# A change to a kernel

A Trainium2 kernel in Tile. Each change is traced through the code before it is run; then its result is given, and at the end why.

## The inputs

From the reference program:

~~~python
D_MODEL = 1024
BATCH = 1
SEQ = 512
DEPTH = 1
DN_HEADS = 8
DN_HEAD_DIM = 128
DN_DIM = DN_HEADS * DN_HEAD_DIM
DN_CHUNK = 64
CONV_WIDTH = 4
SGU_GROUPS = 8
SGU_GROUP_DIM = 128
SGU_DIM = SGU_GROUPS * SGU_GROUP_DIM
SGU_CHUNK = 128
N_GROUPS = 4
EXPERTS_PER_GROUP = 4
N_EXPERTS = N_GROUPS * EXPERTS_PER_GROUP
TOP_K_IN_GROUP = 2
EXPERT_FF = 256
DEEPNORM_ALPHA = (2.0 * DEPTH) ** 0.25
DEEPNORM_BETA = (8.0 * DEPTH) ** -0.25
LN_EPS = 1e-5
NORM_EPS = 1e-6
PROJ_SIZES = (3 * DN_DIM, DN_DIM, DN_HEADS, DN_HEADS, 2 * SGU_DIM, D_MODEL, D_MODEL)
PROJ_DIM = sum(PROJ_SIZES)
kernel_name = "hybrid_deltanet_sgu_hmoe_deepnorm"
_drawn_inputs = setup_inputs
def setup_inputs(seed: int = 0) -> dict:
    key = jax.random.key(seed)
    ks = jax.random.split(key, 24)
    f32 = jnp.float32
    nrm = lambda k, shape, scale: jax.random.normal(k, shape, f32) * scale
    dt = jnp.exp(jax.random.uniform(ks[4], (DEPTH, DN_HEADS), f32,
                                    minval=float(np.log(1e-3)), maxval=float(np.log(1e-1))))
    return {
        "x": nrm(ks[0], (BATCH, SEQ, D_MODEL), 1.0),
        "w_in": nrm(ks[1], (DEPTH, D_MODEL, PROJ_DIM), D_MODEL ** -0.5),
        "conv_w": nrm(ks[2], (DEPTH, CONV_WIDTH, 3 * DN_DIM), CONV_WIDTH ** -0.5),
        "a_log": jnp.log(jax.random.uniform(ks[3], (DEPTH, DN_HEADS), f32, minval=1.0, maxval=16.0)),
        "dt_bias": dt + jnp.log(-jnp.expm1(-dt)),
        "dn_norm_g": 1.0 + nrm(ks[5], (DEPTH, DN_HEAD_DIM), 0.1),
        "w_dn_out": nrm(ks[6], (DEPTH, DN_DIM, D_MODEL), DN_DIM ** -0.5),
        "sgu_ln_g": 1.0 + nrm(ks[7], (DEPTH, SGU_DIM), 0.1),
        "sgu_ln_b": nrm(ks[8], (DEPTH, SGU_DIM), 0.02),
        "spatial_w": nrm(ks[9], (DEPTH, SGU_GROUPS, SGU_CHUNK, SGU_CHUNK), 0.05),
        "spatial_b": 1.0 + nrm(ks[10], (DEPTH, SGU_GROUPS, SGU_CHUNK), 0.1),
        "w_sgu_out": nrm(ks[11], (DEPTH, SGU_DIM, D_MODEL), SGU_DIM ** -0.5),
        "w_out": nrm(ks[12], (DEPTH, D_MODEL, D_MODEL), D_MODEL ** -0.5 * DEEPNORM_BETA),
        "ln1_g": 1.0 + nrm(ks[13], (DEPTH, D_MODEL), 0.1),
        "ln1_b": nrm(ks[14], (DEPTH, D_MODEL), 0.02),
        "router_group_w": nrm(ks[15], (DEPTH, D_MODEL, N_GROUPS), D_MODEL ** -0.5),
        "router_group_b": nrm(ks[16], (DEPTH, N_GROUPS), 0.01),
        "router_expert_w": nrm(ks[17], (DEPTH, D_MODEL, N_EXPERTS), D_MODEL ** -0.5),
        "router_expert_b": nrm(ks[18], (DEPTH, N_EXPERTS), 0.01),
        "expert_w_gate": nrm(ks[19], (DEPTH, N_EXPERTS, D_MODEL, EXPERT_FF), D_MODEL ** -0.5),
        "expert_w_up": nrm(ks[20], (DEPTH, N_EXPERTS, D_MODEL, EXPERT_FF), D_MODEL ** -0.5),
        "expert_w_down": nrm(ks[21], (DEPTH, N_EXPERTS, EXPERT_FF, D_MODEL), EXPERT_FF ** -0.5 * DEEPNORM_BETA),
        "ln2_g": 1.0 + nrm(ks[22], (DEPTH, D_MODEL), 0.1),
        "ln2_b": nrm(ks[23], (DEPTH, D_MODEL), 0.02),
    }
def setup_inputs(seed=0):
    import zlib
    import numpy as np
    out = dict(_drawn_inputs(seed))
    spreads = {}
    factors = {'dn_norm_g': 2.798,
     'sgu_ln_g': 5.025,
     'sgu_ln_b': 45.889,
     'spatial_b': 2.847,
     'router_group_b': 26.886,
     'router_expert_b': 29.559,
     'ln2_b': 2.925}
    for name, (base, spread) in spreads.items():
        noise = np.random.default_rng([zlib.crc32(name.encode()), seed]).standard_normal(out[name].shape)
        drawn = base * np.exp(spread * noise) if base else spread * noise
        out[name] = __import__('jax').numpy.asarray(drawn.astype(out[name].dtype))
    for name, factor in factors.items():
        out[name] = (out[name] * factor).astype(out[name].dtype)
    return out
~~~

## The kernel

This version passes the check below. Parts that the changes do not touch are left out, as marked.

~~~python
import math
from contextlib import ExitStack
import numpy as np
import concourse.bass as bass
import concourse.tile as tile
from concourse import mybir
from concourse._compat import with_exitstack
F32 = mybir.dt.float32
F32R = mybir.dt.float32r
F16 = mybir.dt.float16
BF16 = mybir.dt.bfloat16
I32 = mybir.dt.int32
AF = mybir.ActivationFunctionType
ALU = mybir.AluOpType
AX = mybir.AxisListType
D = 1024
S = 512
NT = 4
H = 8
KT = 8
NE = 16
FF = 256
ALPHA = 2.0 ** 0.25
LN_EPS = 1e-5
NORM_EPS = 1e-6
NEG = -1e30
CAP = 128
NBLK = S // CAP
COLS = {"q": 0, "k": 1024, "v": 2048, "z": 3072, "ab": 4096, "u": 4112, "vs": 5136, "gdn": 6160, "gsgu": 7184}
@with_exitstack
def body(ctx: ExitStack, tc: tile.TileContext, P: dict, out, dbg=None):
    nc = tc.nc
    dbg = dbg or {}
    V, A, G, T, SP = nc.vector, nc.scalar, nc.gpsimd, nc.tensor, nc.sync
    psA = ctx.enter_context(tc.tile_pool(name="psA", bufs=4, space=bass.MemoryType.PSUM))
    psB = ctx.enter_context(tc.tile_pool(name="psB", bufs=4, space=bass.MemoryType.PSUM))
    dram = ctx.enter_context(tc.tile_pool(name="dram", bufs=1, space=bass.MemoryType.DRAM))
    AKB = 196
    CKB = 11.75
    n_all = int((AKB + CKB) * 256)
    first = nc.sbuf_base
    slab = nc.alloc_sbuf_tensor("slab", [128, n_all], F32)
    base = -(-first // 32) * 32
    uid = [0]
    def place(off, n, dt, parts=128):
        uid[0] += 1
        return nc.alloc_sbuf_tensor_at(f"r{uid[0]}", [parts, n], dt, offset=base + off * 4).ap()
    def shaped(ap, shape):
        names = "abcd"[:len(shape)]
        if len(shape) == 1:
            return ap
        return ap.rearrange(f"p ({' '.join(names)}) -> p {' '.join(names)}", **{n: v for n, v in zip(names[1:], shape[1:])})
    def reg(kb, *shape, dt=F32):
        n = int(np.prod(shape))
        o = int(round(kb * 256))
        assert o + n <= n_all, (kb, shape)
        return shaped(place(o, n, dt), shape)
    def regr(kb, *shape):
        return reg(kb, *shape, dt=F32R)
    def both(kb, *shape):
        return reg(kb, *shape), regr(kb, *shape)
    f_ = lambda ap: ap.bitcast(F32)
    def pa():
        t = psA.tile([128, 512], F32, name="pa")
        return t
    def pb():
        t = psB.tile([128, 512], F32, name="pb")
        return t
    def v3(ap, b=128):
        return ap.rearrange("p (a b) -> p a b", b=b)
    coff = [AKB * 256]
    def carve(off, shape, dt, parts=128):
        half = dt in (F16, BF16)
        n = int(np.prod(shape))
        w = (n + 1) // 2 if half else n
        assert off + w <= n_all, (off, shape)
        return shaped(place(off, n, dt, parts), shape), off + -(-w // 8) * 8
    def cst(*shape, dt=F32, parts=128):
        ap, coff[0] = carve(coff[0], shape, dt, parts)
        return ap
    def temps(kb, limit_kb):
        o = [int(kb * 256)]
        def get(*shape, dt=F32, parts=128):
            ap, o[0] = carve(o[0], shape, dt, parts)
            assert o[0] <= limit_kb * 256, (kb, o)
            return ap
        return get
# ... lines 88 to 92 left out
    def bcast(src_ap, n):
        return bass.AP(tensor=src_ap.tensor, offset=src_ap.offset, ap=[[0, 128], [1, n]])
    def brow(al, src_ap, n):
        t = al(n)
        SP.dma_start(t, bcast(src_ap, n))
        return t
    XR = reg(104, NT, D)
    XHI = regr(0, KT, S)
    XLO = regr(16, KT, S)
# ... lines 102 to 106 left out
    K = tc.keep_in_program_order
    WRAW = [32, 40, 48]
    WHI = [56, 64]
    wcnt = [0]
    def split(raw, lo, hi, eng=V, pin=lambda ins: ins):
        pin(A.activation(hi, raw, AF.Copy))
        pin(eng.tensor_tensor(lo, raw, f_(hi), ALU.subtract))
    def wfetch(src):
        i = wcnt[0]
        wcnt[0] += 1
        raw, lo = both(WRAW[i % 3], KT, 256)
        SP.dma_start(raw, src.rearrange("(k p) n -> p k n", p=128))
        return raw, lo, i
    def wload(src, eng=V, fetched=None):
        raw, lo, i = fetched or wfetch(src)
        hi = regr(WHI[i % 2], KT, 256)
        if fetched is None:
            split(raw, lo, hi, eng)
        else:
            for n in range(2):
                ks = slice(n * KT // 2, (n + 1) * KT // 2)
                split(raw[:, ks], lo[:, ks], hi[:, ks], eng, K)
        return hi, lo
    def wcol(name, cch):
        return w_in[:, COLS[name] + cch * 256:COLS[name] + (cch + 1) * 256]
    wab, wabl = both(183, KT, 16)
    wabh = et(KT, 16, dt=F32R)
    SP.dma_start(wab, w_in[:, COLS["ab"]:COLS["ab"] + 16].rearrange("(k p) n -> p k n", p=128))
    w_k0 = wfetch(wcol("k", 0))
# ... lines 136 to 148 left out
    def warm(n):
        p = pb()
        for _ in range(n):
            K(T.matmul(p[:, 0:128], ones, ones, start=True, stop=True))
    warm(8)
    for k in range(KT):
        p = pa()
        for i in range(NT):
# ... lines 157 to 159 left out
    colT = cst(128)
    def mm3(o, lh, ll, rh, rl, first, last, pin=lambda ins: ins):
        pin(T.matmul(o, lh, rh, start=first, stop=False))
        pin(T.matmul(o, lh, rl, start=False, stop=False))
        pin(T.matmul(o, ll, rh, start=False, stop=last))
    def chan_tile(w, j, rh=None, rl=None):
        whi, wlo = w
        p = pa()
        for k in range(KT):
            mm3(p, whi[:, k, j * 128:(j + 1) * 128], wlo[:, k, j * 128:(j + 1) * 128],
                XHI[:, k, :] if rh is None else rh(k), XLO[:, k, :] if rl is None else rl(k),
                k == 0, k == KT - 1)
        return p
    def tok_tile(w, i, lh=None, ll=None):
        whi, wlo = w
        p = pa()
        ts = slice(i * 128, (i + 1) * 128)
        for k in range(KT):
            mm3(p[:, :256], (XHI if lh is None else lh)[:, k, ts], (XLO if ll is None else ll)[:, k, ts],
                whi[:, k, :], wlo[:, k, :], k == 0, k == KT - 1)
        return p[:, :256]
    HC = (H, NT)
    split(wab, wabl, wabh, V, K)
    w_k0 = wload(None, V, w_k0)
    p = pa()
    for k in range(KT):
        mm3(p[:16], wabh[:, k, :], wabl[:, k, :], XHI[:, k, :], XLO[:, k, :], k == 0, k == KT - 1)
    p2 = pb()
    T.transpose(p2[:, :128], rows, ident)
# ... lines 189 to 234 left out
    gcd = dram.tile([32, 128], F32, name="gcd")
    SP.dma_start(gcd, gcT)
    QK = reg(136, NT, H, 128)
    DM = QK
# ... lines 239 to 248 left out
    VT = reg(104, NT, H, 128)
    AT = reg(120, NT, H, 128)
    XM = reg(152, NT, H, 128)
    YM = reg(168, NT, H, 128)
    CONV = [192, 194]
    ccnt = [0]
    def scratch(*shape):
        ccnt[0] += 1
        return reg(CONV[ccnt[0] % 2], *shape)
    def conv_silu(p, n, dst):
        acc = scratch(S)
        wc = lambda j: colT[:, j * 24 + n:j * 24 + n + 1]
        A.activation(acc, p, AF.Copy, scale=wc(3))
        for s in (1, 2, 3):
            V.scalar_tensor_tensor(acc[:, s:], p[:, :S - s], wc(3 - s), acc[:, s:], op0=ALU.mult, op1=ALU.add)
        A.activation(dst, acc, AF.Silu)
# ... lines 265 to 289 left out
    PRD = reg(160, 1024)
    XD = reg(184, 32, 32)
    XDT = reg(188, 32, 32)
    dA = dram.tile([4, 32, 32, 32], F32, name="dA")
    dX = dram.tile([4, 32, 32, 32], F32, name="dX")
    dY = dram.tile([4, 32, 32, 32], F32, name="dY")
# ... lines 296 to 309 left out
    def inv_step(t):
        prd = PRD[:, :t * t].rearrange("p (s j) -> p s j", j=t)
        V.tensor_tensor(prd, XD[:, :t, :t], ADt[:, :t, t:t + 1].to_broadcast([128, t, t]), ALU.mult)
        V.tensor_reduce(XD[:, t, :t], prd.rearrange("p s j -> p j s"), axis=AX.X, op=ALU.add, negate=True)
# ... lines 314 to 382 left out
    SS = reg(184, H, 128)
    QS = reg(188, H, 128)
    KD = reg(192, H, 128)
# ... lines 386 to 433 left out
    Z = reg(152, NT, D)
# ... lines 435 to 441 left out
    def rsqrt(y, t, a):
        n = t.shape[1]
        yi, ti = y.bitcast(I32), t.bitcast(I32)
        V.tensor_scalar(yi, ti, 1, None, op0=ALU.logical_shift_right)
        V.tensor_tensor(yi, magic.to_broadcast([128, n]), yi, ALU.subtract)
        for _ in range(3):
            V.tensor_tensor(a, y, y, ALU.mult)
            V.scalar_tensor_tensor(a, a, -0.5, t, op0=ALU.mult, op1=ALU.mult)
            V.scalar_tensor_tensor(y, a, 1.5, y, op0=ALU.add, op1=ALU.mult)
    OHI = regr(72, NT, H, 128)
    OLO = regr(88, NT, H, 128)
# ... lines 453 to 469 left out
    UG = [both(168 + 2 * gi, S) for gi in range(8)]
# ... lines 471 to 475 left out
    VS = reg(104, NT, D)
# ... lines 477 to 481 left out
    WSR = reg(120, 8, 128)
    WST = reg(124, 8, 128)
    EG = reg(128, 8, 128)
    SP.dma_start(WSR, P["spatial_w"][0].rearrange("g t s -> t g s"))
    G.affine_select(out=WSR, in_=WSR, compare_op=ALU.is_ge, fill=0.0, base=0, pattern=[[0, 8], [-1, 128]],
                    channel_multiplier=1)
    for hh in range(2):
        p = pb()
        for u in range(4):
            T.transpose(p[:, u * 128:(u + 1) * 128], WSR[:, hh * 4 + u], ident)
        A.activation(WST[:, hh * 4:hh * 4 + 4], v3(p), AF.Copy)
    SP.dma_start(EG.rearrange("p a b -> p (a b)"), bcast(P["spatial_b"][0], 1024))
    for hh in range(2):
        p = pb()
        T.matmul(p, ones, WST[:, hh * 4:hh * 4 + 4], start=True, stop=True)
        for u in range(4):
            gi = hh * 4 + u
            V.scalar_tensor_tensor(EG[:, gi], p[:, u * 128:(u + 1) * 128], colT[:, 104 + gi:105 + gi], EG[:, gi],
                                   op0=ALU.mult, op1=ALU.add)
    st, mv = cst(NT, 4, 6), cst(NT, 2)
    lnt, rst, lna, nmr = (cst(NT) for _ in range(4))
    def ln_part(ap, i, n, parts):
        w = D // parts
        V.bn_stats(st[:, i, n], ap[:, n * w:(n + 1) * w])
    def rstd_steps(c):
        yi = rst.bitcast(I32)
        V.tensor_scalar(yi[:, c], lnt.bitcast(I32)[:, c], 1, None, op0=ALU.logical_shift_right)
        V.tensor_tensor(yi[:, c], magic, yi[:, c], ALU.subtract)
        V.tensor_scalar(lnt[:, c], lnt[:, c], -0.5, None, op0=ALU.mult)
        for _ in range(3):
            V.tensor_scalar(lna[:, c], rst[:, c], rst[:, c], lnt[:, c], op0=ALU.mult, op1=ALU.mult)
            V.tensor_scalar(rst[:, c], lna[:, c], 1.5, rst[:, c], op0=ALU.add, op1=ALU.mult)
    def ln_stats(i, parts):
        V.bn_aggr(mv[:, i], st[:, i, 0:parts])
        c = slice(i, i + 1)
        V.tensor_scalar(lnt[:, c], mv[:, i, 1:2], LN_EPS, None, op0=ALU.add)
        rstd_steps(c)
        V.scalar_tensor_tensor(nmr[:, c], mv[:, i, 0:1], -1.0, rst[:, c], op0=ALU.mult, op1=ALU.mult)
    for i in range(NT):
        ln_part(VS[:, i], i, 0, 2)
        ln_part(VS[:, i], i, 1, 2)
        ln_stats(i, 2)
        V.tensor_scalar(VS[:, i], VS[:, i], rst[:, i:i + 1], nmr[:, i:i + 1], op0=ALU.mult, op1=ALU.add)
    GHI = regr(136, 8, S)
    SG = [reg(184, 4, 128), reg(186, 4, 128)]
    for gi in range(8):
        p = pb()
        for i in range(NT):
            T.matmul(p[:, i * 128:(i + 1) * 128], VS[:, i, gi * 128:(gi + 1) * 128], WST[:, gi], start=True, stop=True)
        s_ = SG[gi % 2]
        V.scalar_tensor_tensor(s_, v3(p), colT[:, 96 + gi:97 + gi], EG[:, gi, None, :].to_broadcast([128, 4, 128]),
                               op0=ALU.mult, op1=ALU.add)
        u_, gl_ = UG[gi]
        G.tensor_tensor(u_, u_, s_.rearrange("p a b -> p (a b)"), ALU.mult)
        A.activation(GHI[:, gi], u_, AF.Copy)
        V.tensor_tensor(gl_, u_, f_(GHI[:, gi]), ALU.subtract)
    YHI = regr(104, 8, S)
    YLO = regr(152, 8, S)
    SIG = [reg(184, S), reg(186, S)]
    YT = [reg(188, S), reg(190, S)]
    HT = reg(120, NT, D)
    for i in range(NT):
        SP.dma_start(HT[:, i, :], x_in[:, i, :])
    for cch in range(4):
        cols = slice(cch * 256, (cch + 1) * 256)
        w1 = wload(wcol("gdn", cch))
        for j in range(2):
            p = chan_tile(w1, j)
            A.activation(SIG[j], p, AF.Sigmoid)
        w2 = wload(P["w_dn_out"][0][:, cols])
        for j in range(2):
            p = chan_tile(w2, j, lambda k: OHI[:, :, k], lambda k: OLO[:, :, k])
            V.tensor_tensor(YT[j], p, SIG[j], ALU.mult)
        w3 = wload(wcol("gsgu", cch))
        for j in range(2):
            p = chan_tile(w3, j)
            A.activation(SIG[j], p, AF.Sigmoid)
        w4 = wload(P["w_sgu_out"][0][:, cols])
        for j in range(2):
            n = cch * 2 + j
            p = chan_tile(w4, j, lambda k: GHI[:, k], lambda k: UG[k][1])
            V.tensor_tensor(SIG[j], p, SIG[j], ALU.mult)
            G.tensor_tensor(YT[j], YT[j], SIG[j], ALU.add)
            A.activation(YHI[:, n], YT[j], AF.Copy)
            V.tensor_tensor(YLO[:, n], YT[j], f_(YHI[:, n]), ALU.subtract)
    GR_RAW = [0, 8, 16, 24, 72, 80, 88, 96, 136, 144, 168, 176, 104, 112, 64]
    GR_HI = [56, 32, 40, 48]
    order = []
    for e in range(NE + 1):
        if e < NE:
            order += [(e, 0), (e, 1)]
        if e > 0:
            order.append((e - 1, 2))
    raws, ready = {}, {}
    def eload(n):
        if n >= len(order):
            return
        e, part = order[n]
        kb = GR_RAW[n % len(GR_RAW)]
        if part < 2:
            raw, lo = both(kb, 4, 512)
            ks = slice(part * 512, part * 512 + 512)
            SP.dma_start(raw[:, :, 0:FF], P["expert_w_gate"][0][e][ks].rearrange("(k p) f -> p k f", p=128))
            SP.dma_start(raw[:, :, FF:512], P["expert_w_up"][0][e][ks].rearrange("(k p) f -> p k f", p=128))
        else:
            raw, lo = both(kb, 2, D)
            SP.dma_start(raw, P["expert_w_down"][0][e].rearrange("(k p) d -> p k d", p=128))
        raws[order[n]] = raw, lo
    def esplit(n, eng=None):
        if n >= len(order):
            return
        e, part = order[n]
        raw, lo = raws[order[n]]
        kb = GR_HI[n % len(GR_HI)]
        hi = regr(kb, 4, 512) if part < 2 else regr(kb, 2, D)
        ready[order[n]] = hi, lo
        halves = (slice(0, 2), slice(2, 4)) if part < 2 else (slice(0, 1), slice(1, 2))
        for s in halves:
            K(A.activation(hi[:, s], raw[:, s], AF.Copy))
        def rest(eng):
            for s in halves:
                K(eng.tensor_tensor(lo[:, s], raw[:, s], f_(hi[:, s]), ALU.subtract))
        if eng == "later":
            return rest
        rest(eng or (V if part < 2 or e > 13 else G))
    LNR = reg(184, 2, D)
    def ln_rows(gname, bname, dst):
        SP.dma_start(dst[:, 0], bcast(P[gname][0], D))
        SP.dma_start(dst[:, 1], bcast(P[bname][0], D))
    ln_rows("ln1_g", "ln1_b", LNR)
    wr = reg(192, KT, 20)
    SP.dma_start(wr[:, :, 0:4], P["router_group_w"][0].rearrange("(k p) n -> p k n", p=128))
    SP.dma_start(wr[:, :, 4:20], P["router_expert_w"][0].rearrange("(k p) n -> p k n", p=128))
    late = temps(early[0] / 256, early[1] / 256)
    rb = late(20)
    SP.dma_start(rb[:, 0:4], bcast(P["router_group_b"][0], 4))
    SP.dma_start(rb[:, 4:20], bcast(P["router_expert_b"][0], 16))
    wrs = late(2, 20)
    wrg = cst(KT, 20)
    V.tensor_tensor(wrg, wr, colT[:, 120:128, None].to_broadcast([128, KT, 20]), ALU.mult)
    V.tensor_reduce(wrs[:, 1], wrg.rearrange("p k n -> p n k"), axis=AX.X, op=ALU.add)
    V.tensor_tensor(wrg, wr, colT[:, 112:120, None].to_broadcast([128, KT, 20]), ALU.mult)
    V.tensor_reduce(wrs[:, 0], wrg.rearrange("p k n -> p n k"), axis=AX.X, op=ALU.add)
    p = pb()
    T.matmul(p[:, 0:40], ones, wrs, start=True, stop=True)
    gsb = late(2, 20)
    V.tensor_copy(gsb[:, 0], p[:, 0:20])
    V.tensor_tensor(gsb[:, 1], p[:, 20:40], rb, ALU.add)
    wo = P["w_out"][0]
    wq, po = {}, {}
    def out_half(cch, i, hh):
        whi, wlo = wq[cch]
        if hh == 0:
            po[cch, i] = pa()
        p = po[cch, i][:, 0:256]
        ts = slice(i * 128, (i + 1) * 128)
        for k in range(hh * 4, hh * 4 + 4):
            mm3(p, YHI[:, k, ts], YLO[:, k, ts], whi[:, k], wlo[:, k], k == 0, k == KT - 1,
                *([K] if cch > 1 else []))
        if hh == 1:
            hc = HT[:, i, cch * 256:(cch + 1) * 256]
            V.scalar_tensor_tensor(hc, hc, ALPHA, p, op0=ALU.mult, op1=ALU.add)
            ln_part(HT[:, i], i, cch, 4)
    for cch in range(4):
        wq[cch] = wload(wo[:, cch * 256:(cch + 1) * 256])
        if cch < 2:
            for i in range(NT):
                for hh in range(2):
                    out_half(cch, i, hh)
    for n in range(12):
        eload(n)
    hD = dram.tile([S, D], F32, name="hD")
    lg = late(NT, 20)
# ... lines 655 to 675 left out
    PT = [reg(192 + n, 2, 128) for n in range(4)]
    RO = reg(54, NT, 2, 128, dt=BF16)
    EO, EA, rk2 = cst(NT, 2, 16), cst(NT, 16, dt=BF16), cst(NT, 2)
    TE = late(NT, 2, 2, 16, dt=BF16)
    cmp, ra, rb_, oh2, s16 = rt(5, 4, 4), rt(5, 4), rt(5, 4), rt(2, 5, 4), rt(16)
    def normalize(i, w):
        a, b = HT[:, i, 0:w], HT[:, i, w:D]
        A.activation(b, b, AF.Identity, scale=rst[:, i:i + 1], bias=nmr[:, i:i + 1])
        G.tensor_tensor(b, b, LNR[:, 0, w:D], ALU.mult)
        G.tensor_tensor(b, b, LNR[:, 1, w:D], ALU.add)
        V.scalar_tensor_tensor(a, a, rst[:, i:i + 1], LNR[:, 1, 0:w], op0=ALU.mult, op1=ALU.add)
    ptc, plg, ptl = [0], {}, {}
    def transposes(i, cch):
        p = pb()
        for u in range(2):
            k = cch * 2 + u
            K(T.transpose(p[:, u * 128:(u + 1) * 128], HT[:, i, k * 128:(k + 1) * 128], ident))
        ptl[i, cch] = PT[ptc[0] % 4]
        ptc[0] += 1
        A.activation(ptl[i, cch], v3(p[:, 0:256]), AF.Copy)
    def logits_part(i, cch):
        if cch == 0:
            plg[i] = pa()
        for u in range(2):
            k = cch * 2 + u
            K(T.matmul(plg[i][:20, :128], wrg[:, k, :], ptl[i, cch][:, u], start=k == 0, stop=k == KT - 1))
        if cch == 3:
            A.activation(lgT, plg[i][:20, :128], AF.Copy)
    def rank_one_hot(ro, rk, i):
        for n in range(2):
            V.tensor_scalar(ro[:, i, n], irb, rk[:, i, n:n + 1], None, op0=ALU.is_equal)
# ... lines 707 to 712 left out
        A.activation(lns[:, c], mv[:, i, 1:2], AF.Sqrt, bias=eps1)
        V.tensor_scalar(lnt[:, c], mv[:, i, 1:2], -0.5, -0.5 * LN_EPS, op0=ALU.mult, op1=ALU.add)
        a, b = HT[:, i, 0:w], HT[:, i, w:D]
        V.scalar_tensor_tensor(a, a, mv[:, i, 0:1], LNR[:, 0, 0:w], op0=ALU.subtract, op1=ALU.mult)
        V.reciprocal(rst[:, c], lns[:, c])
        V.tensor_scalar(lna[:, c], rst[:, c], rst[:, c], lnt[:, c], op0=ALU.mult, op1=ALU.mult)
        V.tensor_scalar(rst[:, c], lna[:, c], 1.5, rst[:, c], op0=ALU.add, op1=ALU.mult)
        V.scalar_tensor_tensor(nmr[:, c], mv[:, i, 0:1], -1.0, rst[:, c], op0=ALU.mult, op1=ALU.mult)
        A.activation(b, b, AF.Identity, scale=rst[:, i:i + 1], bias=nmr[:, i:i + 1])
        G.tensor_tensor(b, b, LNR[:, 0, w:D], ALU.mult)
        G.tensor_tensor(b, b, LNR[:, 1, w:D], ALU.add)
        V.scalar_tensor_tensor(a, a, rst[:, i:i + 1], LNR[:, 1, 0:w], op0=ALU.mult, op1=ALU.add)
        stored[i] = SP.dma_start(hD[i * 128:(i + 1) * 128], HT[:, i])
        V.scalar_tensor_tensor(lgb, gsb[:, 0], nmr[:, i:i + 1], gsb[:, 1], op0=ALU.mult, op1=ALU.add)
        V.scalar_tensor_tensor(lg[:, i], plt[:, :20], rst[:, i:i + 1], lgb, op0=ALU.mult, op1=ALU.add)
        gj = lambda ap: ap.rearrange("p (g j) -> p g j", j=4)
        lj = gj(lg[:, i])
        full = [128, 5, 4, 4]
        V.tensor_tensor(cmp, lj[:, :, None, :].to_broadcast(full), lj[:, :, :, None].to_broadcast(full), ALU.is_ge)
        V.tensor_tensor(cmp, cmp, below[:, None].to_broadcast(full), ALU.mult)
        V.tensor_reduce(ra, cmp, axis=AX.X, op=ALU.add)
        V.tensor_reduce(rb_, cmp.rearrange("p g j k -> p g k j"), axis=AX.X, op=ALU.add)
        V.tensor_tensor(ra, ra, rb_, ALU.subtract)
        V.tensor_tensor(oh2, ra[:, None].to_broadcast([128, 2, 5, 4]),
                        places[:, :, None].to_broadcast([128, 2, 5, 4]), ALU.is_le)
        goh = oh2[:, 0, 0, :, None].to_broadcast([128, 4, 4])
        V.tensor_tensor(gj(EA[:, i]), oh2[:, 1, 1:5], goh, ALU.mult)
        V.tensor_tensor(gj(EO[:, i, 0]), oh2[:, 0, 1:5], goh, ALU.mult)
        V.tensor_tensor(EO[:, i, 1], EA[:, i], EO[:, i, 0], ALU.subtract)
    def ranks(i):
        p = pb()
        for m in range(i + 1):
            K(T.matmul(p[:, 0:16], upper_s if m == i else ones_b, EA[:, m], start=m == 0, stop=m == i))
        for n in range(2):
            V.scalar_tensor_tensor(s16, EO[:, i, n], 1.0, p[:, 0:16], op0=ALU.mult, op1=ALU.mult,
                                   accum_out=rk2[:, i, n:n + 1])
        rank_one_hot(RO, rk2, i)
        V.tensor_scalar(TE[:, i, :, 0], EO[:, i], float(128 * i), None, op0=ALU.mult)
        V.tensor_scalar(TE[:, i, :, 1], EO[:, i], pid, None, op0=ALU.mult)
    stored = {}
    for step in """c20a c20b c21a t00 c21b l00 t01 c22a l01 t02 c22b l02 t10 c30a l10 t11 c30b l11 t12 c31a t03 l12
                   c31b l03 t20 c32a f0 t13 l20 t21 c32b l13 l21 t22 c23a f1 t23 l22 r0 c23b l23 t30 c33a f2 l30 t31
                   r1 c33b l31 t32 l32 t33 r2 l33 f3 w8 r3""".split():
        kind, v = step[0], [int(x) for x in step[1:3] if x.isdigit()]
        if kind == "c":
            out_half(v[0], v[1], int(step[3] == "b"))
        else:
            {"t": transposes, "l": logits_part, "f": finish, "r": ranks, "w": warm}[kind](*v)
    eload(12)
    with tc.issue_after(stored[NT - 1].ins):
        eload(13)
    nxt = [2]
    def splits(n=1):
        for _ in range(n):
            esplit(nxt[0])
            nxt[0] += 1
    NL = 12
    sli, idx, gsl = cst(NT, 2, dt=I32), cst(16, dt=I32), cst(16)
    rke = cst(NE - NL, NT)
    rkv = rke.rearrange("p e i -> p i e")
    def rank_tokens(dst, ro):
        p = pb()
        for i in range(NT):
            for n in range(2):
                for m in range(2):
                    K(T.matmul(p[:, 0:16], ro[:, i, n], TE[:, i, n, m], start=i + n + m == 0,
                               stop=i == NT - 1 and n + m == 2))
        V.tensor_copy(dst, p[:, 0:16])
    p = pb()
    for i in range(NT):
        K(T.matmul(p[:, 0:16], ones_b, EA[:, i], start=i == 0, stop=i == NT - 1))
    rank_tokens(idx, RO)
    cmx = rt(1)
    V.tensor_reduce(cmx, p[:, 0:16], axis=AX.X, op=ALU.max)
    cmi = cst(1, dt=I32)
    V.tensor_copy(cmi, cmx)
    XG = [reg(o, D) for o in (184, 188, 192, 160, 164)]
    def gather(e):
        if e < NE:
            return G.indirect_dma_start(out=XG[e % 5], out_offset=None, in_=hD,
                                        in_offset=bass.IndirectOffsetOnAxis(ap=idx[:, e:e + 1], axis=0))
    earlier = esplit(0, "later")
    gather(0)
    second = gather(1)
    gt = cst(NT, 2)
    ge, pg, gm = rt(NT, 4), rt(NT), rt(NT)
    V.tensor_reduce(gm, lg[:, :, 0:4], axis=AX.X, op=ALU.max)
    V.tensor_tensor(ge, lg[:, :, 0:4], gm[:, :, None].to_broadcast([128, NT, 4]), ALU.subtract)
    A.activation(ge, ge, AF.Exp)
    V.tensor_reduce(pg, ge, axis=AX.X, op=ALU.add)
    V.tensor_scalar(pg, pg, ALPHA, None, op0=ALU.mult)
    ml, e2, t1, eid, s32 = rt(NT, 2), rt(NT), rt(NT), cst(NT, 2), rt(NT, 2, 16)
    V.tensor_tensor(s32, EO, lg[:, :, None, 4:20].to_broadcast([128, NT, 2, 16]), ALU.mult)
    V.tensor_reduce(ml, s32, axis=AX.X, op=ALU.add)
    V.tensor_tensor(e2, ml[:, :, 1], ml[:, :, 0], ALU.subtract)
    A.activation(e2, e2, AF.Exp)
    V.scalar_tensor_tensor(t1, e2, 1.0, pg, op0=ALU.add, op1=ALU.mult)
    V.reciprocal(gt[:, :, 0], t1)
    V.tensor_tensor(gt[:, :, 1], gt[:, :, 0], e2, ALU.mult)
    V.tensor_tensor(s32, EO, iof[:, None, None, :].to_broadcast([128, NT, 2, 16]), ALU.mult)
    V.tensor_reduce(eid, s32, axis=AX.X, op=ALU.add)
    yO = dram.tile([(NBLK - 1) * NE * CAP, D], F32, name="yO")
    iD = dram.tile([NE * (NBLK - 1), CAP, 1], I32, name="iD")
    with tc.issue_after(second.ins):
        most = nc.values_load(cmi[0:1, 0:1], min_val=0, max_val=S,
                              skip_runtime_bounds_check_because="a count of tokens")
    gto = cst(NT, 2)
    with tc.If(most > CAP):
        OW, OX, OXT, OY = reg(40, 2048), reg(160, D), reg(164, KT, 128), reg(160, D)
        OS, OFT = reg(164, FF), reg(165, FF)
        ORO = reg(164, NT, 2, 128, dt=BF16)
        oidx, ork, oi = cst(NBLK - 1, 16, dt=I32), cst(NT, 2), cst(1, dt=I32)
        V.tensor_scalar(gto, rk2, float(CAP), None, op0=ALU.is_ge)
        V.tensor_tensor(gto, gt, gto, ALU.mult)
        for b in range(1, NBLK):
            V.tensor_scalar(ork, rk2, float(CAP * b), None, op0=ALU.subtract)
            for i in range(NT):
                rank_one_hot(ORO, ork, i)
            rank_tokens(oidx[:, b - 1], ORO)
            SP.dma_start(iD.rearrange("(e b) p o -> p b (e o)", b=NBLK - 1)[:, b - 1], oidx[:, b - 1])
        with tc.For_i(0, NE, 1) as eo:
            wex = lambda nm, r: P[nm][0][bass.ds(eo, 1)].rearrange("o (k p) f -> p (o k) f", p=128)[:, r]
            for b in range(1, NBLK):
                SP.dma_start(oi, iD[bass.ds(eo * (NBLK - 1) + (b - 1), 1)].rearrange("b p o -> p (b o)"))
                G.indirect_dma_start(out=OX, out_offset=None, in_=hD,
                                     in_offset=bass.IndirectOffsetOnAxis(ap=oi[:, 0:1], axis=0))
                for hh in range(2):
                    p = pb()
                    for u in range(4):
                        k = hh * 4 + u
                        T.transpose(p[:, u * 128:(u + 1) * 128], OX[:, k * 128:(k + 1) * 128], ident)
                    V.tensor_copy(OXT[:, hh * 4:hh * 4 + 4], v3(p))
                p = pa()
                OGU = OW.rearrange("p (k f) -> p k f", f=512)
                for hh in range(2):
                    ks = slice(hh * 4, hh * 4 + 4)
                    SP.dma_start(OGU[:, :, 0:FF], wex("expert_w_gate", ks))
                    SP.dma_start(OGU[:, :, FF:512], wex("expert_w_up", ks))
                    for k in range(4):
                        T.matmul(p, OXT[:, hh * 4 + k], OGU[:, k], start=hh + k == 0, stop=hh * 4 + k == KT - 1)
                A.activation(OS, p[:, 0:FF], AF.Silu)
                V.tensor_tensor(OS, OS, p[:, FF:512], ALU.mult)
                p = pb()
                for f in range(2):
                    T.transpose(p[:, f * 128:(f + 1) * 128], OS[:, f * 128:(f + 1) * 128], ident)
                V.tensor_copy(OFT, p[:, 0:256])
                OD = OW.rearrange("p (k d) -> p k d", d=D)
                SP.dma_start(OD, wex("expert_w_down", slice(0, 2)))
                for n in range(2):
                    p = pa()
                    ns = slice(n * 512, (n + 1) * 512)
                    for f in range(2):
                        T.matmul(p, OFT[:, f * 128:(f + 1) * 128], OD[:, f, ns], start=f == 0, stop=f == 1)
                    V.tensor_copy(OY[:, ns], p)
                SP.dma_start(yO[bass.ds(eo * ((NBLK - 1) * CAP) + (b - 1) * CAP, CAP)], OY)
        osl, oslf = cst(NT, 2, dt=I32), cst(NT, 2)
        V.tensor_scalar(oslf, rk2, float(-CAP), 0.0, op0=ALU.add, op1=ALU.max)
        V.scalar_tensor_tensor(oslf, eid, float((NBLK - 1) * CAP), oslf, op0=ALU.mult, op1=ALU.add)
        V.tensor_copy(osl, oslf)
        for i in range(NT):
            for n in range(2):
                G.indirect_dma_start(out=OX, out_offset=None, in_=yO,
                                     in_offset=bass.IndirectOffsetOnAxis(ap=osl[:, i, n:n + 1], axis=0))
                V.scalar_tensor_tensor(HT[:, i], OX, gto[:, i, n:n + 1], HT[:, i], op0=ALU.mult, op1=ALU.add)
    A.activation(gto[:, 0, 0:1], ones[:, 0:1], AF.Silu)
    warm(10)
    later = esplit(1, "later")
    behind = V.memset(gto[:, 0, 1:2], 0.0)
    with tc.issue_after(behind.ins):
        earlier(V)
        GE, GB = cst(NT, 2, 16), cst(NT, 2, 3, 16, dt=BF16)
        V.tensor_tensor(GE, EO, gt[:, :, :, None].to_broadcast([128, NT, 2, 16]), ALU.mult)
        for n in range(3):
            V.tensor_copy(GB[:, :, :, n], GE)
            if n < 2:
                V.tensor_tensor(GE, GE, GB[:, :, :, n], ALU.subtract)
        ZROW = NL * CAP
        slf, ovr = cst(NT, 2), cst(NT, 2)
        V.tensor_scalar(ovr, rk2, float(CAP), None, op0=ALU.is_ge)
        V.scalar_tensor_tensor(slf, eid, float(CAP), rk2, op0=ALU.mult, op1=ALU.add)
        V.scalar_tensor_tensor(slf, ovr, float(ZROW), slf, op0=ALU.mult, op1=ALU.add)
        V.tensor_scalar(sli, slf, float(ZROW), None, op0=ALU.min)
        rs4 = cst(NT, NE - NL, 2)
        V.tensor_tensor(rs4.rearrange("p i e n -> p i n e"), EO[:, :, :, NL:NE],
                        rk2[:, :, :, None].to_broadcast([128, NT, 2, NE - NL]), ALU.mult)
        V.tensor_reduce(rkv, rs4, axis=AX.X, op=ALU.add)
        V.scalar_tensor_tensor(rkv, EA[:, :, NL:NE], -1.0, rkv, op0=ALU.add, op1=ALU.add)
    XGH, XGL = regr(152, KT, 128), regr(156, KT, 128)
    SGB, FHH = cst(FF), cst(2, 128, dt=F32R)
    FHL = carve(mixer_only, (2, 128), F32R)[0]
    yD = dram.tile([ZROW + 1, D], F32, name="yD")
    Y_LAST = [(regr(o, D), regr(o + 4, D)) for o in (136, 144, 168, 176)]
    OHT = [regr(o, S) for o in (188, 190, 192, 194)]
    def turn(e, hh):
        if e >= NE:
            return
        p = pb()
        for u in range(4):
            k = hh * 4 + u
            K(T.transpose(p[:, u * 128:(u + 1) * 128], XG[e % 5][:, k * 128:(k + 1) * 128], ident))
        hs = slice(hh * 4, hh * 4 + 4)
        K(A.activation(XGH[:, hs], v3(p), AF.Copy))
        K(V.tensor_tensor(XGL[:, hs], v3(p), f_(XGH[:, hs]), ALU.subtract))
    pgu = {}
    used = [0]
    def kmm3(*args):
        K(T.matmul(args[0], args[1], args[3], start=args[5], stop=False))
        K(T.matmul(args[0], args[1], args[4], start=False, stop=False))
        K(T.matmul(args[0], args[2], args[3], start=False, stop=args[6]))
    def gate_up(e, part):
        if e >= NE:
            return
        if part == 0:
            pgu[e] = pa()
        wh, wl = ready[(e, part)]
        for k in range(4):
            kk = part * 4 + k
            kmm3(pgu[e], XGH[:, kk], XGL[:, kk], wh[:, k], wl[:, k], kk == 0, kk == KT - 1)
        used[0] += 1
        eload(used[0] - 1 + len(GR_RAW))
    def down(e, n):
        wh, wl = ready[(e, 2)]
        p = pa()
        ns = slice(n * 512, (n + 1) * 512)
        for f in range(2):
            kmm3(p, FHH[:, f], FHL[:, f], wh[:, f, ns], wl[:, f, ns], f == 0, f == 1)
        if n == 1:
            used[0] += 1
            eload(used[0] - 1 + len(GR_RAW))
        w_ = gsl[:, e:e + 1]
        yo = XG[(e + 2) % 5]
        if e >= NL:
            yh, yl = Y_LAST[e - NL]
            K(A.activation(yh[:, ns], p, AF.Copy, scale=w_))
            K(V.scalar_tensor_tensor(yl[:, ns], p, w_, f_(yh[:, ns]), op0=ALU.mult, op1=ALU.subtract))
        elif n == 0:
            K(V.tensor_scalar(yo[:, ns], p, w_, None, op0=ALU.mult))
        else:
            K(A.activation(yo[:, ns], p, AF.Copy, scale=w_))
            SP.dma_start(yD[e * CAP:(e + 1) * CAP], yo)
    def swiglu(e):
        if e < NE:
            K(A.activation(SGB, pgu[e][:, 0:FF], AF.Silu))
            K(V.tensor_tensor(SGB, SGB, pgu[e][:, FF:512], ALU.mult))
    acc = {}
    def rows_of_last(i, n, ms, pool=pb):
        if ms[0] == 0:
            acc[i, n] = pool()
        for m in ms:
            for y in Y_LAST[m]:
                K(T.matmul(acc[i, n], OHT[m][:, i * 128:(i + 1) * 128], y[:, n * 512:(n + 1) * 512],
                           start=m == 0 and y is Y_LAST[m][0], stop=m == NE - NL - 1 and y is Y_LAST[m][1]))
    EPS2 = LN_EPS / ALPHA ** 2
    eps2 = cst(1)
    G.memset(eps2, EPS2)
    G.memset(SGB[0:1], 0.0)
    for n in range(4):
        SP.dma_start(yD[ZROW:ZROW + 1, n * 256:(n + 1) * 256], SGB[0:1])
    for e in range(2, 5):
        gather(e)
    turn(0, 0)
    turn(0, 1)
    later(V)
    splits()
    gate_up(0, 0)
    p = pb()
    for i in range(NT):
        for n in range(2):
            T.matmul(p[:, 0:48], RO[:, i, n], GB[:, i, n].rearrange("p a b -> p (a b)"),
                     start=i + n == 0, stop=i == NT - 1 and n == 1)
    V.tensor_copy(gsl, p[:, 0:16])
    V.tensor_tensor(gsl, gsl, p[:, 16:32], ALU.add)
    V.tensor_tensor(gsl, gsl, p[:, 32:48], ALU.add)
    eload(14)
    turn(1, 0)
    splits()
    gate_up(0, 1)
    turn(1, 1)
    swiglu(0)
    splits()
    rkD = dram.tile([(NE - NL) * NT, 128], F32, name="rkD")
    p = pb()
    T.transpose(p[:(NE - NL) * NT, :128], rke.rearrange("p e i -> p (e i)"), ident)
    rkT = cst(128, parts=(NE - NL) * NT)
    A.activation(rkT, p[:(NE - NL) * NT, :128], AF.Copy)
    SP.dma_start(rkD, rkT)
    for e in range(NE):
        gate_up(e + 1, 0)
        if e < NE - 2:
            splits()
        p = pb()
        for f in range(2):
            K(T.transpose(p[:, f * 128:(f + 1) * 128], SGB[:, f * 128:(f + 1) * 128], ident))
        K(A.activation(FHH, v3(p[:, 0:256]), AF.Copy))
        K(V.tensor_tensor(FHL, v3(p[:, 0:256]), f_(FHH), ALU.subtract))
        turn(e + 2, 0)
        if e == NE - 1:
            rows_of_last(1, 0, (0, 1))
        gate_up(e + 1, 1)
        splits()
        turn(e + 2, 1)
        gather(e + 5)
        if e == NL - 2:
            OHR = reg(24, NE - NL, NT, 128)
            SP.dma_start(OHR, bass.AP(tensor=rkD.tensor, offset=rkD.offset,
                                      ap=[[0, 128], [NT * 128, NE - NL], [128, NT], [1, 128]]))
        swiglu(e + 1)
        splits()
        down(e, 0)
        down(e, 1)
        if e == NE - 2:
            rows_of_last(0, 0, (0, 1))
            rows_of_last(0, 1, (0, 1))
        if e == NL:
            YG = [[reg(o + 4 * n, D) for n in range(2)] for o in (72, 80, 88, 96)]
            for i in range(NT):
                for n in range(2):
                    K(G.indirect_dma_start(out=YG[i][n], out_offset=None, in_=yD,
                                           in_offset=bass.IndirectOffsetOnAxis(ap=sli[:, i, n:n + 1], axis=0)))
            for i in range(NT):
                for n in range(2):
                    K(G.tensor_tensor(HT[:, i], HT[:, i], YG[i][n], ALU.add))
        if e == NL:
            for m in range(NE - NL):
                K(V.tensor_scalar(OHT[m], OHR[:, m].rearrange("p i t -> p (i t)"), pid, None, op0=ALU.is_equal))
        if e == NE - 3:
            LNR2 = reg(160, 2, D)
            ln_rows("ln2_g", "ln2_b", LNR2)
    out_v = out.rearrange("b (i p) d -> p (b i) d", p=128)
    lsm, lnm, lss, lsd = cst(NT, 2), cst(NT), cst(NT), cst(NT)
    K(A.activation(lsd[:, 0:1], eps2, AF.Sqrt))
    JUNK = reg(32, NT, D)
    def total(i):
        for n in range(2):
            h_ = HT[:, i, n * 512:(n + 1) * 512]
            K(V.scalar_tensor_tensor(h_, acc[i, n], 1.0, h_, op0=ALU.mult, op1=ALU.add, accum_out=lsm[:, i, n:n + 1]))
        K(V.tensor_scalar(lnm[:, i:i + 1], lsm[:, i, 0:1], lsm[:, i, 1:2], -1.0 / D, op0=ALU.add, op1=ALU.mult))
        K(A.activation(JUNK[:, i], HT[:, i], AF.Square, bias=lnm[:, i:i + 1], accum_out=lss[:, i:i + 1]))
        K(A.activation(lsd[:, i:i + 1], lss[:, i:i + 1], AF.Sqrt, scale=1.0 / D, bias=eps2))
    def inv_std(i):
        c = slice(i, i + 1)
        K(V.tensor_scalar(lnt[:, c], lss[:, c], -0.5 / D, -0.5 * EPS2, op0=ALU.mult, op1=ALU.add))
        K(V.reciprocal(rst[:, c], lsd[:, c]))
        K(V.tensor_scalar(lna[:, c], rst[:, c], rst[:, c], lnt[:, c], op0=ALU.mult, op1=ALU.mult))
        K(V.tensor_scalar(rst[:, c], lna[:, c], 1.5, rst[:, c], op0=ALU.add, op1=ALU.mult))
        K(V.tensor_tensor(nmr[:, c], lnm[:, c], rst[:, c], ALU.mult))
    def half1(i, w):
        a = HT[:, i, 0:w]
        K(V.scalar_tensor_tensor(a, a, lnm[:, i:i + 1], LNR2[:, 0, 0:w], op0=ALU.add, op1=ALU.mult))
    def half2(i, w):
        a, b = HT[:, i, 0:w], HT[:, i, w:D]
        K(A.activation(b, b, AF.Identity, scale=rst[:, i:i + 1], bias=nmr[:, i:i + 1]))
        K(V.scalar_tensor_tensor(a, a, rst[:, i:i + 1], LNR2[:, 1, 0:w], op0=ALU.mult, op1=ALU.add))
        K(G.tensor_tensor(b, b, LNR2[:, 0, w:D], ALU.mult))
        K(G.tensor_tensor(b, b, LNR2[:, 1, w:D], ALU.add))
        if i == NT - 1:
            SP.dma_start(out_v[:, i, 0:w], a)
            SP.dma_start(out_v[:, i, w:D], b)
        else:
            SP.dma_start(out_v[:, i], HT[:, i])
    for i, n in ((0, 0), (0, 1), (1, 0)):
        rows_of_last(i, n, (2,))
    for i, n in ((0, 0), (0, 1), (1, 0)):
        rows_of_last(i, n, (3,))
    ALL = tuple(range(NE - NL))
    for i, n, pool in ((1, 1, pa), (2, 0, pa), (2, 1, pa), (3, 0, pa), (3, 1, pb)):
        rows_of_last(i, n, ALL, pool)
    W2 = [448, 448, 576, 896]
    total(0)
    half1(0, W2[0])
    for i in range(NT):
        if i + 1 < NT:
            total(i + 1)
        inv_std(i)
        half2(i, W2[i])
        if i + 1 < NT:
            half1(i + 1, W2[i + 1])
_INS = ["x", "w_in", "conv_w", "a_log", "dt_bias", "dn_norm_g", "w_dn_out", "sgu_ln_g", "sgu_ln_b", "spatial_w",
        "spatial_b", "w_sgu_out", "w_out", "ln1_g", "ln1_b", "router_group_w", "router_group_b", "router_expert_w",
        "router_expert_b", "expert_w_gate", "expert_w_up", "expert_w_down", "ln2_g", "ln2_b"]
def kernel(**inputs):
    import concourse.bacc as bacc
    from concourse.bass_utils import run_bass_kernel_spmd
    nc = bacc.Bacc("TRN2", target_bir_lowering=False, num_devices=1)
    arrays, params = {}, {}
    for name in _INS:
        a = np.ascontiguousarray(inputs[name])
        arrays[f"in_{name}_dram"] = a
        params[name] = nc.dram_tensor(f"in_{name}_dram", a.shape, mybir.dt.from_np(a.dtype), kind="ExternalInput").ap()
    out = nc.dram_tensor("out_0_dram", (1, S, D), F32, kind="ExternalOutput").ap()
    with tile.TileContext(nc) as tc:
        body(tc, params, out)
    r = run_bass_kernel_spmd(nc, [arrays], core_ids=[0])
    return r.results[0]["out_0_dram"]
~~~

## The check

Each version is built for the chip and then run in the instruction-level simulator with its race detector on. The run must end, and the outputs must be finite and agree with the reference within bounds. A version can fail by a data race, a semaphore race, a deadlock, NaN or inf, wrong values, a read of memory that it has not written, or a refusal by the build. The simulator fills memory that was never written with NaN and refuses most reads of bytes that still belong to an earlier tile. Tile gives a tile its slot at its first write; tiles of one tag take their slots in the order in which the code first writes them, while other ready work may be reordered; a deadlock over slots is found when the kernel is built.

## Change 1, to the kernel above

~~~diff
--- before.py
+++ after.py
@@ -564,8 +564,8 @@
             G.tensor_tensor(YT[j], YT[j], SIG[j], ALU.add)
             A.activation(YHI[:, n], YT[j], AF.Copy)
             V.tensor_tensor(YLO[:, n], YT[j], f_(YHI[:, n]), ALU.subtract)
-    GR_RAW = [0, 8, 16, 24, 72, 80, 88, 96, 136, 144, 168, 176, 104, 112, 64]
-    GR_HI = [56, 32, 40, 48]
+    GR_RAW = [0, 8, 16, 24, 72, 80, 88, 96, 136, 144, 168, 176, 104, 112, 64, 48]
+    GR_HI = [56, 40, 32]
     order = []
     for e in range(NE + 1):
         if e < NE:
@@ -792,8 +792,8 @@
             return G.indirect_dma_start(out=XG[e % 5], out_offset=None, in_=hD,
                                         in_offset=bass.IndirectOffsetOnAxis(ap=idx[:, e:e + 1], axis=0))
     earlier = esplit(0, "later")
-    gather(0)
-    second = gather(1)
+    for e in range(4):
+        last_gather = gather(e)
     gt = cst(NT, 2)
     ge, pg, gm = rt(NT, 4), rt(NT), rt(NT)
     V.tensor_reduce(gm, lg[:, :, 0:4], axis=AX.X, op=ALU.max)
@@ -813,14 +813,14 @@
     V.tensor_reduce(eid, s32, axis=AX.X, op=ALU.add)
     yO = dram.tile([(NBLK - 1) * NE * CAP, D], F32, name="yO")
     iD = dram.tile([NE * (NBLK - 1), CAP, 1], I32, name="iD")
-    with tc.issue_after(second.ins):
+    with tc.issue_after(last_gather.ins):
         most = nc.values_load(cmi[0:1, 0:1], min_val=0, max_val=S,
                               skip_runtime_bounds_check_because="a count of tokens")
     gto = cst(NT, 2)
     with tc.If(most > CAP):
-        OW, OX, OXT, OY = reg(40, 2048), reg(160, D), reg(164, KT, 128), reg(160, D)
-        OS, OFT = reg(164, FF), reg(165, FF)
-        ORO = reg(164, NT, 2, 128, dt=BF16)
+        OW, OX, OXT, OY = reg(40, 2048), reg(164, D), reg(32, KT, 128), reg(164, D)
+        OS, OFT = reg(36, FF), reg(37, FF)
+        ORO = reg(38, NT, 2, 128, dt=BF16)
         oidx, ork, oi = cst(NBLK - 1, 16, dt=I32), cst(NT, 2), cst(1, dt=I32)
         V.tensor_scalar(gto, rk2, float(CAP), None, op0=ALU.is_ge)
         V.tensor_tensor(gto, gt, gto, ALU.mult)
@@ -901,7 +901,7 @@
     SGB, FHH = cst(FF), cst(2, 128, dt=F32R)
     FHL = carve(mixer_only, (2, 128), F32R)[0]
     yD = dram.tile([ZROW + 1, D], F32, name="yD")
-    Y_LAST = [(regr(o, D), regr(o + 4, D)) for o in (136, 144, 168, 176)]
+    Y_LAST = [(regr(o, D), regr(o + 4, D)) for o in (8, 16, 24, 0)]
     OHT = [regr(o, S) for o in (188, 190, 192, 194)]
     def turn(e, hh):
         if e >= NE:
@@ -968,8 +968,7 @@
     G.memset(SGB[0:1], 0.0)
     for n in range(4):
         SP.dma_start(yD[ZROW:ZROW + 1, n * 256:(n + 1) * 256], SGB[0:1])
-    for e in range(2, 5):
-        gather(e)
+    gather(4)
     turn(0, 0)
     turn(0, 1)
     later(V)
@@ -984,6 +983,7 @@
     V.tensor_tensor(gsl, gsl, p[:, 16:32], ALU.add)
     V.tensor_tensor(gsl, gsl, p[:, 32:48], ALU.add)
     eload(14)
+    eload(15)
     turn(1, 0)
     splits()
     gate_up(0, 1)
@@ -998,8 +998,7 @@
     SP.dma_start(rkD, rkT)
     for e in range(NE):
         gate_up(e + 1, 0)
-        if e < NE - 2:
-            splits()
+        splits()
         p = pb()
         for f in range(2):
             K(T.transpose(p[:, f * 128:(f + 1) * 128], SGB[:, f * 128:(f + 1) * 128], ident))
@@ -1013,13 +1012,13 @@
         turn(e + 2, 1)
         gather(e + 5)
         if e == NL - 2:
-            OHR = reg(24, NE - NL, NT, 128)
+            OHR = reg(0, NE - NL, NT, 128)
             SP.dma_start(OHR, bass.AP(tensor=rkD.tensor, offset=rkD.offset,
                                       ap=[[0, 128], [NT * 128, NE - NL], [128, NT], [1, 128]]))
         swiglu(e + 1)
-        splits()
         down(e, 0)
         down(e, 1)
+        splits()
         if e == NE - 2:
             rows_of_last(0, 0, (0, 1))
             rows_of_last(0, 1, (0, 1))
@@ -1041,7 +1040,7 @@
     out_v = out.rearrange("b (i p) d -> p (b i) d", p=128)
     lsm, lnm, lss, lsd = cst(NT, 2), cst(NT), cst(NT), cst(NT)
     K(A.activation(lsd[:, 0:1], eps2, AF.Sqrt))
-    JUNK = reg(32, NT, D)
+    JUNK = reg(104, NT, D)
     def total(i):
         for n in range(2):
             h_ = HT[:, i, n * 512:(n + 1) * 512]
~~~

### Trace

1. The hunks in order.
- `GR_RAW` gains slot 48 (16 raw slots of 8 KB); `GR_HI` becomes [56, 40, 32], three slots.
- Gathers 0 to 3 now stand ahead of the `If` (XG at 184, 188, 192, 160); `issue_after` follows gather 3.
- `If` scratch: OX/OY 164, OXT 32, OS 36, OFT 37, ORO 38; OW stays at 40 to 48.
- `Y_LAST` moves to 8, 16, 24, 0.
- Only `gather(4)` (164) remains after the `If`.
- `eload(15)` is added.
- The first `splits()` of the loop becomes unconditional.
- `OHR` moves to 0; the third `splits()` moves behind `down(e, 1)`.
- `JUNK` moves to 104 to 120.

2. The list `order`: n=0 is (0,0), n=1 is (0,1); then (e,0) is 3e-1, (e,1) is 3e, (e-1,2) is 3e+1 for e=1..15; (15,2) is n=47, length 48.

3. Hi ring, slot `GR_HI[n % 3]`. Does a split overwrite a hi part before its matmuls are written? Before the loop: esplit 0 goes to 56, 1 to 40, 2 to 32, `gate_up(0,0)` reads n=0, split 3 goes to 56 over n=0, `gate_up(0,1)` reads n=1, split 4 goes to 40 over n=1. Both overwritten parts were read earlier in the code. `nxt` is 5.
- e=0: `gate_up(1,0)` reads n=2 (32), split 5 to 32; `gate_up(1,1)` reads n=3 (56), split 6 to 56; both `down` read n=4 (40), split 7 to 40.
- General trip: reads 3e+2, 3e+3, 3e+4, each followed by the split of n+3 into the same slot.
- e=13: splits 44, 45, 46. e=14: reads 44, splits 47 into 32 (47 % 3 = 2, as 44); reads 45 and 46; splits 48 and 49 return at once. e=15: `down(15, ·)` finds `ready[(15,2)]`.
The unconditional split at e=14 is what supplies n=47. The moved third split keeps n=4+3e alive through `down(e, 1)`. The ring holds.

4. Raw ring, slot `GR_RAW[n % 16]`. After the use of part u-1 comes `eload(used[0] - 1 + len(GR_RAW))`, which loads n+16 into the slot of n; uses run in the order of `order`, so the `lo` in that slot has been read. Explicit loads cover 0 to 15; `gate_up(0,0)` issues 16. Split n+3 follows use n, its load followed use n-13, so `raws[order[n]]` exists. Slot 48 to 56 held `WRAW[2]` and RO (`reg(54, NT, 2, 128, dt=BF16)`). RO is last read in the `gsl` matmuls, which stand before `eload(14)` and `eload(15)`. The DMA over RO is therefore a write after those reads, through a differently named tensor at the same bytes. `place` names every region anew, and the earlier `esplit(3)` wrote 48 to 56 the same way; the tracking that Tile applies by tile access history must cover these aliases for any ring here to work.

5. Last loads per low slot: n=32 into 0, 33 into 8, 34 into 16, 35 into 24. n=32 is (11,0), read at e=10 by `gate_up(11,0)`; 33 at e=10 by `gate_up(11,1)`; 34 is (10,2), read at e=10; 35 is (12,0), read at e=11. Loads 48 to 51 return at once, so these slots are free afterwards. The remaining loads: 36 to 39 into 72, 80, 88, 96; 40 to 43 into 136, 144, 168, 176; 44 into 104, 45 into 112, 46 into 64, 47 into 48.

6. `OHR` at 0, 4·4·128 words = 8 KB, written at e=10 after `gate_up(11,0)` has read n=32: free. It is read at e=12 when OHT is built. `Y_LAST[3]` (0 and 4) is written by `down(15, ·)`, three trips later. `Y_LAST[0]` at 8 is written at e=12, `[1]` at 16 at e=13, `[2]` at 24 at e=14, all after the last reads in step 5. Nothing else writes 0 to 32 before `rows_of_last`.

7. YG keeps 72, 80, 88, 96, each two rows of 4 KB, but the residents changed with the ring length. With 15 slots the last loads there were n=34 to 37, all read by the end of `down(11, 1)`. Now they are 36 (12,1), 37 (11,2), 38 (13,0), 39 (13,1). 36 and 37 are read at e=11; 38 and 39 are read at e=12 by `gate_up(13,0)` and `gate_up(13,1)`. The YG gathers stand in `if e == NL:` after `down(12, 1)`, so all four parts are read first in the code. Were their splits done? Split 38 is the first of e=11, 39 the second. No later load targets these slots, since 52 and up exceed 47. The margin is smaller, yet the order holds.

8. LNR2 at 160 to 168, written at e=13: XG[3] and XG[4] serve experts 13 and 14 (turned at e=11, e=12) and `yo` up to e=11. Untouched by the change; n=42 at 168 begins just past it. OHT at 188 to 196 is likewise unchanged.

9. `JUNK` covers 104 to 120: raw n=44 and 45, last read at e=14 by `gate_up(15, ·)`. It is only written, after the loop, and ends where HT begins at 120. No overlap with `Y_LAST` or hi slots.

10. Early gathers. XG[2] at 192 to 196 overlaps `wr`, last read when `wrg` is made, and PT, last read in `logits_part` before `r3`. XG[3] at 160 to 164 overlaps YLO (152 to 168), last read by `c33b`. XG[0] and XG[1] overlap LNR, last read in `finish`. Each gather reads `idx`, written by `rank_tokens(idx, RO)` just above, and `hD`, stored in `finish`. The Trainium skill's DMA page states that a DMA reading what an earlier DMA wrote needs the completion semaphore; Tile generates that wait from the shared `hD` tile. The location of `rt` tiles is left out (partly left out: `rt`, `early`), and is not guessed at.

11. The `If` body. Live across it below 196: hi n=0 at 56, raw 0 to 13 (0 to 32, 72 to 120, 136 to 152, 168 to 184), HT at 120 to 136, RO at 54 to 56, XG[0..3]. OX/OY take 164 to 168, which is XG[4], now gathered only afterwards. OXT 32 to 36, OS 36 to 37, OFT 37 to 38, ORO 2 KB at 38 to 40, OW 40 to 48. Hi slots 40 and 32 are first written by `esplit(1, "later")` and split 2 after the `If`. 32 to 48 held `WRAW` copies, whose `lo` was last read by the `out_half` matmuls, before the `If`. No live data is hit, whether the branch runs or not.

12. Queues and PSUM. No `pa`/`pb` call is added or moved. On GpSimd the `rest` subtracts of down parts still follow their loads, and the pinned order `K` follows the code, so every wait points backwards. `eload(15)` on SP waits for the `gsl` matmuls, which need nothing later on SP.

13. Weighing. Every ring reuse has its last read earlier in the code, so no wrong value or unwritten read follows. The riskiest new accesses are `eload(15)` over RO, closed by its place after the `gsl` matmuls, and the YG gathers over n=38 and 39, closed by `gate_up(e + 1, 1)` preceding them at e=12. The version should pass.

Verdict before the run: it passes the check (chance of passing: 77 in 100).

### Result

The version passed the check.

## Why change 1 passed

A near version read memory that it had not written, or went out of bounds:

~~~text
RuntimeError: Attempt to read data for sbuf tensor r390_5823 (id: 396) accessed memory that's potentially conflicting with
  - r398_5900 (line 47, id: 404)
~~~

From that version to this one:

~~~diff
--- before.py
+++ after.py
@@ -999,6 +999,5 @@
     for e in range(NE):
         gate_up(e + 1, 0)
-        if e < NE - 2:
-            splits()
+        splits()
         p = pb()
         for f in range(2):
@@ -1018,7 +1017,7 @@
                                       ap=[[0, 128], [NT * 128, NE - NL], [128, NT], [1, 128]]))
         swiglu(e + 1)
-        splits()
         down(e, 0)
         down(e, 1)
+        splits()
         if e == NE - 2:
             rows_of_last(0, 0, (0, 1))
~~~

`esplit` writes the high half of part n into `GR_HI[n % len(GR_HI)]`, now three slots. The deciding rule comes from the code: split n+3 must stand after the last matmul that reads part n.

The tightest place is the down weights. Trip e reads n=3e+4 in both `down` calls, and its third `splits()` writes n=3e+7 into the same slot, 40. Placing that `splits()` behind `down(e, 1)` keeps it right.

In the near version it stood before `down(e, 0)`. At e=0, split 7 (expert 1's down part) overwrote slot 40 before `down(0, 0)` read n=4.

The message does not name the parts, but `place` calls can be counted after split 4: `rkT` 1, `eload` 2, split 5 1, `eload` 2, split 6 1, split 7 1. That makes 8, the gap from r390 to r398, so this is very likely the pair. On a chip the read would take expert 1's high weights (not run).

The original kernel had the same order, protected by four slots: n=4 at 56, n=7 at 48.

The guard `if e < NE - 2:` does not bear on the fault. With it kept, split 47 would follow `gate_up(15, 1)` into slot 32, whose n=44 is already read (not run).

The trace in hindsight. Step 3 decided it: the ring was run by hand, and it saw that the moved third split keeps n=3e+4 alive through `down(e, 1)`. Step 13 ranked `eload(15)` over RO and the YG gathers as riskiest, while the near version broke in the ring of step 3.

Step 4 rested on the assumption that Tile orders differently named regions over the same bytes. The pass with the race detector on supports it for this simulated run. Step 10 rested on left-out lines (`rt`, `early`, part of `finish`); the run met no conflict there. Whether the `If` body of step 11 executed is not shown.

To carry over. When a ring of hand-placed SBUF slots is shortened, number the parts and check, for each write into slot n % length, that every reader of the previous occupant stands earlier in the code. A prefetch order that was safe with four slots may need a line moved with three.
